# A change to a kernel

A Trainium2 kernel in raw Bass. Each change is traced through the code before it is run; then its result is given, and at the end why.

## The inputs

From the reference program:

~~~python
D_MODEL = 2048
BATCH = 1
SEQ = 256
DEPTH = 1
MIX_WIDTH = D_MODEL
RWKV_WIDTH = MIX_WIDTH // 2
RWKV_HEAD = 64
RWKV_HEADS = RWKV_WIDTH // RWKV_HEAD
DECAY_LORA = 64
AAA_LORA = 64
GATE_LORA = 160
RWKV_LN_EPS = 64e-5
ATT_WIDTH = MIX_WIDTH - RWKV_WIDTH
ATT_HEAD = 128
ATT_HEADS = ATT_WIDTH // ATT_HEAD
ATT_KV_HEADS = 2
IDX_HEADS = 16
IDX_HEAD = 64
TOPK_MAX = 256
Q_BLOCK = 128
ROPE_THETA = 500000.0
N_MEM = 256
CROSS_HEADS = 4
CROSS_HEAD = 128
D_FF = 4 * D_MODEL
NORM_EPS = 1e-5
RWKV_SPLITS = (RWKV_WIDTH, RWKV_WIDTH, RWKV_WIDTH, DECAY_LORA, AAA_LORA, GATE_LORA)
ATT_SPLITS = (ATT_WIDTH, ATT_KV_HEADS * ATT_HEAD, ATT_KV_HEADS * ATT_HEAD,
              IDX_HEADS * IDX_HEAD, IDX_HEAD, IDX_HEADS)
RWKV_COLS = sum(RWKV_SPLITS)
ATT_COLS = sum(ATT_SPLITS)
IN_COLS = RWKV_COLS + ATT_COLS
GRID_W = 64
CTX_LEN = 256
N_MIXERS = 3
N_MOD = 6
EPS = 1e-6
NEG_INF = -1e30
D_FF_2 = 5632
FFN_CONV = 3
CHUNK = 128
A_WIDTH = 2 * D_MODEL
A_GROUPS = 16
NA_HEADS = 16
def setup_inputs(seed=0):
    out = dict(first_inputs(seed))
    for name, value in second_inputs(seed + 1).items():
        if name != "x":
            out[name + "_2"] = value
    return out
def setup_inputs(seed=0):
    import zlib
    import numpy as np
    out = dict(_drawn_inputs(seed))
    spreads = {}
    factors = {'a0': 3.11,
     'k_k': 3.615,
     'lnx_w': 5.928,
     'lnx_b': 6.297,
     'norm_cross': 8.0,
     'norm_mem': 8.0,
     'norm_mlp': 7.546,
     'ffn_conv_b_2': 5.219}
    for name, (base, spread) in spreads.items():
        noise = np.random.default_rng([zlib.crc32(name.encode()), seed]).standard_normal(out[name].shape)
        drawn = base * np.exp(spread * noise) if base else spread * noise
        out[name] = jnp.asarray(drawn.astype(out[name].dtype))
    for name, factor in factors.items():
        out[name] = (out[name] * factor).astype(out[name].dtype)
    return out
~~~

## The kernel

This version passes the check below. Parts that the changes do not touch are left out, as marked.

~~~python
from contextlib import ExitStack
import numpy as np
import concourse.bass as bass
from concourse import mybir
F32 = mybir.dt.float32
F32R = mybir.dt.float32r
I32 = mybir.dt.int32
U8 = mybir.dt.uint8
ALU = mybir.AluOpType
ACT = mybir.ActivationFunctionType
AX_X = mybir.AxisListType.X
P = 128
T = 256
D = 2048
DC = D // P
HEAD = 64
RW = 1024
RWT = RW // P
CH = 64
FF2 = 5632
FF2C = FF2 // P
AWC = 4096 // P
RING = 4
SLOT = 1024
EPS_1 = 1e-5
EPS_2 = 1e-6
EPS_HEAD = 64e-5
THETA = 500000.0
ATT_SCALE = 128 ** -0.5
IDX_SCALE = 16 ** -0.5 * 64 ** -0.5
N_SEL = 64
ADA_MIX = 64
ADA_MLP = 64
W_IN = [8] * 12
MIX_OUT = [8] * 4
KV_CROSS = [8] * 2
Q_CROSS = [8]
O_CROSS = [2] * 4
MLP = [8] * 8
A_V = [8] * 8
A_UO = [8] * 8
FFN = [8] * 12
FFN_TAIL = [8] * 6 + [6] * 4
COL = {}
# ... lines 45 to 51 left out
NPAR = _n
T_R, T_K, T_V, T_Q, T_KA, T_VA, T_QI, T_LORA, T_KI = 0, 8, 16, 24, 32, 34, 36, 44, 47
NT = 48
TW = T + 1
C_ID, C_ONES, C_BLK1, C_BLK64, C_ROPE, C_ROPEI, C_DUP, C_DUPR = range(8)
class Steps:
    def __init__(self, sems, names):
        self.sems, self.names, self.next = sems, names.split(), [0] * len(sems)
    def wait(self, eng, g, i, name):
        eng.wait_ge(self.sems[g], len(self.names) * i + self.names.index(name) + 1)
    def done(self, ins, g, name):
        assert self.names[self.next[g]] == name, (self.names[self.next[g]], name)
        self.next[g] = (self.next[g] + 1) % len(self.names)
        ins.then_inc(self.sems[g], 1)
def make_mixers(nc, at, sem, A, K, e):
    proj, par, col, one, ps, ident, act_in = (e[x] for x in "proj par col one ps ident act_in".split())
# ... lines 68 to 70 left out
    def lane(name, shape, off, stride):
        return [at(f"{name}{g}", shape, off + g * stride) for g in lanes]
    W = 32 * K
# ... lines 74 to 119 left out
    def steps(name, names):
        return Steps([sem(f"{name}{g}") for g in lanes], names)
    RD = steps("rwkv_d", "r0 r k0 k v0 v kr kq ld cs cp km kv kk am k2 bp bo at rt b0 bt kt tb l0 l1 l2 l3 m0 x0 xt0 "
                         "m1 m2 xt1 x1 m3 xt2 x2 m4 xt3 x3 m5 xt4 x4 xt5 zw r2 mt1 mt2 n0 n1 n2 s2a s2b s3a s3b "
                         "ya yb yc yq ve vi yn yw yo yg lo")
    RA = steps("rwkv_a", "sg aa gg e1 e2 e3 root ta c1 c2 c3 c4 c5 za ac y1 vr hi")
    RT = steps("rwkv_t", "lora kn bs tr ll p0 p1 q1 p2 q2 p3 q3 p4 q4 p5 q5 w au ry mn s1 s2 yy mu va")
# ... lines 127 to 134 left out
    ID = steps("index_d", "t u q a0 a1 a2 a3")
    IA = steps("index_a", "rl0 rl1")
    IT = steps("index_t", "rope sc")
    JD = Steps([sem("sel_d")], "ki1 ki2 ki3 wi ka0 kb0 kc0 ka1 kb1 kc1 z cp " +
               " ".join(f"m{r}{b} r{r}{b}" for r in range(8) for b in range(2)) + " eq bi")
    JT = Steps([sem("sel_t")], "kd wt k0 k1")
    JA = Steps([sem("sel_a")], "s0 s1 s2 s3")
    JP = Steps([sem("sel_p")], "c0 c1 d0 d1")
    HD = Steps([sem("att_d")], "vf t0 u0 q0 vc t1 u1 q1 sm0 ma0 mb0 ng0 t2 u2 q2 sm1 ma1 mb1 ng1 rc0 na0 nb0 "
                               "t3 u3 q3 sm2 ma2 mb2 ng2 rc1 na1 nb1 lo0 sm3 ma3 mb3 ng3 rc2 na2 nb2 lo1 "
                               "rc3 na3 nb3 lo2 lo3")
    HA = Steps([sem("att_a")], "ea0 eb0 ea1 eb1 pc0 h0 ea2 eb2 pc1 h1 ea3 eb3 pc2 h2 pc3 h3")
    HT = Steps([sem("att_t")], "vt r0 r1 s0 r2 s1 pt0 o0 r3 s2 pt1 o1 s3 pt2 o2 pt3 o3")
    RWKV_ALL = len(RD.names) * 4
    def sync(sp):
        sp.wait_ge(e["xn_ready"], DC)
        with sp.Fori(0, ADA_MIX // 4) as i:
            for r in range(4):
                sp.wait_ge(mada_sum, 8 * i + 2 * r + 1)
                sp.dma_start(land[:, r, :], A["ada"][bass.ds(4 * i + r, 1), :, :].rearrange("a p c -> (a p) c"))\
                  .then_inc(mada_in[r], 16)
        sp.wait_ge(mada_sum, 7 + 2 * ADA_MIX)
        for q in range(4):
            sp.dma_start(e["h"][:, 4 * q:4 * q + 4, :], A["xT"][:, 4 * q:4 * q + 4, :]).then_inc(e["h_in"], 16)
        sp.wait_ge(mada_red, 5)
    def sync_attention(sp):
        for g in lanes:
            sp.wait_ge(RD.sems[g], RWKV_ALL)
        sp.dma_start(cm[:, :, :], A["const"][:, C_ROPE:C_ROPE + 4, :]).then_inc(cm_in, 16)
    def loads(act):
        act.dma_start(blk[:, :, :], A["const"][:, C_BLK1:C_BLK1 + 2, :]).then_inc(mk_in, 16)
        act.dma_start(mk[:, :, :], A["masks"]).then_inc(mk_in, 16)
# ... lines 167 to 191 left out
        def link(ins):
            ins.then_inc(tab_p, 1)
            k[0] += 1
            pool.wait_ge(tab_p, k[0])
# ... lines 196 to 304 left out
    def shifted(dve, dst, tile, mu, first, second):
        if isinstance(tile, int):
            now, before = proj[:, tile, 1:TW], proj[:, tile, 0:T]
        else:
            now, before = one(proj[:, bass.ds(tile, 1), 1:TW]), one(proj[:, bass.ds(tile, 1), 0:T])
        first(dve.tensor_tensor(dst, before, now, ALU.subtract))
        second(dve.scalar_tensor_tensor(dst, dst, mu, now, ALU.mult, ALU.add))
# ... lines 312 to 317 left out
        def link(ins):
            ins.then_inc(pre_d, 1)
            k[0] += 1
            dve.wait_ge(pre_d, k[0])
# ... lines 322 to 325 left out
            def do(g, name, ins, chain=True):
                RD.done(ins, g, name)
                if chain:
                    RD.wait(dve, g, i, name)
# ... lines 330 to 375 left out
            def level(g, lv):
                return dve.tensor_tensor(bt[g][:, :, :], lm[g][:, :, 0, :],
                                         mk[:, 4 + lv:5 + lv, :].to_broadcast([P, 4, P]), ALU.mult)
# ... lines 379 to 451 left out
        def jd(name, ins, chain=False):
            JD.done(ins, 0, name)
            if chain:
                JD.wait(dve, 0, 0, name)
# ... lines 456 to 501 left out
            def hd_(name, ins, chain=False):
                HD.done(ins, 0, name)
                if chain:
                    HD.wait(dve, 0, i, name)
            def rope(k):
                HT.wait(dve, 0, i, f"r{k}")
                q = one(proj[:, bass.ds(T_Q + 4 * i + k, 1), 1:TW])
                hd_(f"t{k}", dve.tensor_tensor(rt[k % 2][:, 0, :], ps[:, 4 * (k % 2), 0:T], tab[:, 1, :], ALU.mult))
                hd_(f"u{k}", dve.tensor_tensor(rt[k % 2][:, 1, :], q, tab[:, 0, :], ALU.mult), True)
                hd_(f"q{k}", dve.tensor_tensor(qs[k % 2][:, :], rt[k % 2][:, 0, :], rt[k % 2][:, 1, :], ALU.add))
# ... lines 512 to 686 left out
            def rope(k):
                if k >= 2:
                    HD.wait(pe, 0, i, f"t{k - 2}")
                HT.done(pe.matmul(ps[:, 4 * (k % 2), 0:T], cm[:, 0, :], one(proj[:, bass.ds(T_Q + 4 * i + k, 1), 1:TW]),
                                  start=True, stop=True), 0, f"r{k}")
# ... lines 692 to 719 left out
def schedule(loop, iters, lens, split, evac, primed=False, ahead=None, aside=None):
    S, R = sum(lens), RING + 1
    due, end = {}, 0
    for g, ln in enumerate(lens):
        end += ln
        for t in range(4):
            due.setdefault(max(R, end + 1 + (t * ln) // 8), []).append((g, t))
    assert max(due) < S + R
    for p in range(RING if primed else 0, R):
        split(0, p)
    def body(i, last):
        for p in range(R, S + R):
            if p < S:
                split(i, p)
            elif not last:
                split(i + 1, p - S)
            elif ahead and p - S < RING:
                ahead(0, p - S)
            for g, t in due.get(p, ()):
                evac(i, g, t)
            if aside:
                aside(p)
    loop(iters, body)
def looped(eng):
    def loop(iters, body):
        if iters > 1:
            with eng.Fori(0, iters - 1) as i:
                body(i, False)
        body(iters - 1, True)
    return loop
def staged(t, *stages):
    for s, f in enumerate(stages):
        if t >= s and f:
            f(t - s)
    if t == 3:
        for q in range(1, len(stages)):
            for s in range(q, len(stages)):
                if stages[s]:
                    stages[s](3 - (s - q))
class Lin:
    def __init__(self, n0, g0, lens, iters):
        self.n0, self.g0, self.lens, self.iters, self.S = n0, g0, lens, iters, sum(lens)
        self.ends = [sum(lens[:k + 1]) for k in range(len(lens))]
        assert n0 % RING == 0 and self.S % RING == 0 and (iters == 1 or len(lens) % 2 == 0)
    def slot(self, i, p):
        return self.n0 + i * self.S + p
    def group(self, i, g):
        return self.g0 + i * len(self.lens) + g
    def tile(self, i, g, t):
        return 4 * self.group(i, g) + t
    def bank(self, g, t):
        return 4 * ((self.g0 + g) % 2) + t
def build(nc, A, out):
    ctx = ExitStack()
    def sem(name):
        return ctx.enter_context(nc.semaphore(name))
    def sems(names):
        return [sem(x) for x in names.split()]
    base = (nc.sbuf_base + 31) // 32 * 32
    room = nc.sbuf_usable_end - base - 32
    nc.alloc_sbuf_tensor("arena", [P, room], U8)
    K = 1024
    def at(name, shape, off, dt=F32, end=None):
        size = 4
        for d in shape[1:]:
            size *= d
        assert off + size <= (room if end is None else end), (name, off, size)
        return nc.alloc_sbuf_tensor_at(name, shape, dt, offset=base + off)
    O_RAW, O_HI, O_LO, O_XN, O_ACT, O_P = 16 * K, 32 * K, 48 * K, 64 * K, 96 * K, 128 * K
    O_KV = O_P + (NT * TW * 4 + 31) // 32 * 32
    O_ADA = O_KV + 8 * K
    O_PAR = O_ADA + 8 * K
    O_TMP = O_PAR + (NPAR * 4 + 31) // 32 * 32
# ... lines 793 to 803 left out
    tt = at("tt", [P, 4, T], O_TMP + 4 * K)
# ... lines 805 to 808 left out
    ones = at("ones", [P, P], O_TMP + 10 * K + 512)
    mod = at("mod", [P, 96 + 2 * DC], O_TMP + 11 * K)
    silu_c = at("silu_c", [P, DC], O_TMP + 11 * K + 512)
    zero = at("zero", [P, 1], O_TMP + 11 * K + 576)
    ada = at("ada", [P, 16, 512], O_P)
    memx = at("memx", [P, DC, T], O_KV)
    sqm = at("sqm", [P, 4, T], O_P)
    ssm = at("ssm", [P, T], O_P + 4 * K)
# ... lines 817 to 831 left out
    yc = at("yc", [P, 4, T], O_P + 8 * K)
    fin = at("fin", [P, DC, T], O_P + 16 * K)
    ps = ctx.enter_context(nc.psum_tensor("ps", [P, 8, 512], F32))
    def col(name, j=0, n=1):
        c = COL[name] + j
        return par[:, bass.ds(c, n)] if not isinstance(c, int) else par[:, c:c + n]
    def one(x):
        return x.rearrange("p a c -> p (a c)")
    L, n, g = {}, 0, 0
    for name, it, lens in [("w_in", 6, [8, 8]), ("mix_out", 1, [8] * 4), ("kv", 1, [8, 8]), ("q", 1, [8]),
                           ("o", 1, [2] * 4), ("mlp", 4, [8] * 8), ("a_v", 4, [8, 8]), ("a_uo", 2, [8] * 8),
                           ("ffn", 2, [8] * 12), ("ffn_tail", 1, [8] * 6 + [6] * 4)]:
        L[name] = Lin(n, g, lens, it)
        n += it * sum(lens)
        g += it * len(lens)
    NSLOT = n
    MEM_AT, CROSS_AT = 18, 11
    AHEAD = {"mix_out": "kv", "kv": "q", "q": "o", "o": "mlp", "mlp": "a_v", "a_v": "a_uo", "a_uo": "ffn",
             "ffn": "ffn_tail"}
    w_landed = [sem(f"w_landed{r}") for r in range(RING)]
    adaq_landed = [sem(f"adaq_landed{r}") for r in range(2)]
    ada_landed = [sem(f"ada_landed{r}") for r in range(2)]
    hi_done, lo_done, slot_used, tile_done, hl_done, evac_done = sems(
        "hi_done lo_done slot_used tile_done hl_done evac_done")
    ada_sum, adaq_w, adaq_sum, ada_red, mod_done = sems("ada_sum adaq_w adaq_sum ada_red mod_done")
    par_in, h_in, const_in, mem_in, mix_in, out_in = sems("par_in h_in const_in mem_in mix_in out_in")
    sq_done, ss_done, stat_done, rt_done, rs_done, rstd_done = sems(
        "sq_done ss_done stat_done rt_done rs_done rstd_done")
    rs2_done, xp_done, xh_done, xn_ready = sems("rs2_done xp_done xh_done xn_ready")
    h_sum, r_done, ah_done, ai_ready, g_done, v_done = sems("h_sum r_done ah_done ai_ready g_done v_done")
    cols_zero, silu_done, h_normed, fin_done = sems("cols_zero silu_done h_normed fin_done")
    x_t, x_a, x_d = sems("x_t x_a x_d")
    m_t, m_a, m_d = sems("m_t m_a m_d")
    y_done, y_sum, s_done, pads = sems("y_done y_sum s_done pads")
    NORM = {nm: k for k, nm in enumerate(["mix", "mem", "cross", "mlp", "final", "g0", "av", "g1", "out"])}
    SQ, k = {}, 0
    for nm, c in [("mix", 16), ("mem", 16), ("cross", 16), ("mlp", 16), ("final", 32), ("av", 32), ("g1", 16),
                  ("out", 16)]:
        SQ[nm] = (k, k + c)
        k += c
    XP = {nm: 16 * k for k, nm in enumerate(["mix", "mem", "cross", "mlp", "g0", "g1"])}
    HS = {"mix_out": (0, "cross"), "o": (16, "mlp"), "mlp": (32, "final"), "a_uo": (96, "g1"),
          "ffn": (128, "out"), "ffn_tail": (160, "out")}
    SQ_AT = {"mix_out": SQ["cross"][0], "o": SQ["mlp"][0], "mlp": SQ["final"][0], "a_uo": SQ["g1"][0],
             "ffn": SQ["out"][0], "ffn_tail": SQ["out"][0]}
    def sums_h(nm, i):
        return nm != "ffn" and isinstance(i, int) and i == L[nm].iters - 1
    AI = {"mlp": 0, "a_uo": 64, "ffn": 96, "ffn_tail": 128}
    def apart(eng):
        eng.nop(nofuse=True)
    mixer = make_mixers(nc, at, sem, A, K, dict(O_HI=O_HI, O_ACT=O_ACT, O_KV=O_KV, proj=proj, par=par,
                                                col=col, one=one, ps=ps, ident=ident, act_in=act_in,
                                                evac_done=evac_done, apart=apart, memx=memx, mem_in=mem_in, h=h, h_in=h_in,
                                                ones=ones, silu_c=silu_c, silu_done=silu_done, mod=mod,
                                                mod_done=mod_done, xn_ready=xn_ready, O_RAW=O_RAW, par_in=par_in,
                                                O_HL=O_TMP,
                                                p_done=8 + 4 * 12))
    stat_bank = {nm: L[ph].bank(0, 0) for nm, ph in [("mix", "w_in"),
                                                     ("mlp", "mlp"), ("final", "a_v"), ("g0", "a_v"), ("av", "a_uo"),
                                                     ("g1", "ffn")]}
    stat_bank["mem"], stat_bank["cross"] = L["mix_out"].bank(2, 0), L["kv"].bank(1, 0)
    stat_bank["out"] = L["ffn_tail"].bank(10, 0)
    norm_after = {"mlp": L["mlp"].g0, "final": L["a_v"].g0,
                  "g0": L["a_v"].g0, "av": L["a_uo"].g0, "g1": L["ffn"].g0, "out": L["ffn_tail"].g0 + 10}
    ada_bank = stat_bank["final"] + 1
    FT = {"ffn": 0, "ffn_tail": 64}
    FC = {"ffn": 0, "ffn_tail": 32}
    def tile_wait(eng, lin, i, g, t):
        if t < 3:
            eng.wait_ge(tile_done, 3 * lin.group(i, g) + t + 1)
        else:
            eng.wait_ge(slot_used, lin.slot(i, lin.ends[g]) + RING)
    XT = Steps([x_t], "vt0 vt1 s0 s1 pt0 o0 s2 pt1 o1 s3 pt2 o2 pt3 o3")
    XA = Steps([x_a], "v0 e00 e01 e10 e11 pc0 h0 e20 e21 pc1 h1 e30 e31 pc2 h2 pc3 h3")
    XD = Steps([x_d], "v1 sm0 mx0 ng0 sm1 mx1 ng1 rc0 na0 nb0 sm2 mx2 ng2 rc1 na1 nb1 lo0 sm3 mx3 ng3 rc2 na2 nb2 lo1 "
# ... lines 907 to 958 left out
        def scores(k):
            if k >= 2:
                XD.wait(pe, 0, 0, f"sm{k - 2}")
            for b in range(2):
                ins = pe.matmul(ps[:, 4 * (k % 2), b * T:(b + 1) * T], qx[:, k, b * P:(b + 1) * P], kv[:, k, :],
                                start=True, stop=True)
            XT.done(ins, 0, f"s{k}")
# ... lines 966 to 986 left out
    ML = range(4)
    scaled, turn, turned, mixed, shaped = (sems(" ".join(f"{x}{r}" for r in ML))
                                           for x in ("scaled", "turn", "turned", "mixed", "shaped"))
    def mixing_scalar(act):
        with act.Fori(0, 4) as i:
            for r in ML:
                act.wait_ge(turn[r], i + 1)
                act.activation(vtok[r][:, :, :], ps[:, 2 * r, :].rearrange("p (a b) -> p a b", a=4), ACT.Copy)\
                   .then_inc(turned[r], 1)
    def mixing_vector(dve):
        def scale(i, r):
            if not (isinstance(i, int) and i == 0):
                dve.wait_ge(turn[r], i)
            v = vmix[:, 2 * r:2 * r + 2, :] if isinstance(i, int) else vmix[:, bass.ds(8 * i + 2 * r, 2), :]
            v = vmix[:, 8 * i + 2 * r:8 * i + 2 * r + 2, :] if isinstance(i, int) else v
            dve.tensor_tensor(vstat[r][:, :, :], v, rstd[:, :].unsqueeze(1).to_broadcast([P, 2, T]), ALU.mult)\
               .then_inc(scaled[r], 1)
        def shape(i, r):
            dve.wait_ge(mixed[r], i + 1)
            for q in range(2):
                dve.scalar_tensor_tensor(
                    vmix[:, bass.ds(8 * i + 2 * r + q, 1), :].rearrange("p a (n t) -> p (a n) t", n=2),
                    ps[:, 2 * r + 1, q * T:(q + 1) * T].rearrange("p (n t) -> p n t", n=2),
                    col("g_v", 8 * i + 2 * r + q),
                    bsb[:, bass.ds(4 * i + r, 1), :].to_broadcast([P, 2, P]), ALU.mult, ALU.add).then_inc(shaped[r], 1)
        for r in ML:
            dve.sem_inc(shaped[r], 2)
        for r in ML:
            scale(0, r)
# ... lines 1016 to 1023 left out
    def mixing_tensor(pe):
        def transpose(i, r):
            pe.wait_ge(scaled[r], i + 1)
            for q in range(2):
                for c in range(2):
                    ins = pe.transpose(ps[:, 2 * r, (2 * q + c) * P:(2 * q + c + 1) * P],
                                       vstat[r][:, q, c * P:(c + 1) * P], ident[:, :])
            ins.then_inc(turn[r], 1)
        def mix(i, r):
            pe.wait_ge(shaped[r], 2 * i + 2)
            pe.wait_ge(turned[r], i + 1)
            for q in range(4):
                ins = pe.matmul(ps[:, 2 * r + 1, q * P:(q + 1) * P], vtok[r][:, q, :],
                                one(wst[:, bass.ds(4 * i + r, 1), :]), start=True, stop=True)
            ins.then_inc(mixed[r], 1)
        for r in ML:
            transpose(0, r)
        with pe.Fori(0, 3) as i:
            for r in ML:
                mix(i, r)
                transpose(i + 1, r)
        for r in ML:
            mix(3, r)
    block = ctx.enter_context(nc.Block())
    @block.sync
    def _(sp):
        for q in range(4):
            sp.dma_start(h[:, 4 * q:4 * q + 4, :], A["xT"][:, 4 * q:4 * q + 4, :]).then_inc(h_in, 16)
        def load(n, r):
            sp.wait_ge(lo_done, n + 1)
            sp.dma_start(raw[:, r, :], A["stream"][bass.ds(n, 1), :, :].rearrange("a p c -> (a p) c"))\
              .then_inc(w_landed[r], 16)
        def load_ada(m, r):
            sp.wait_ge(ada_sum, 2 * m + 1)
            sp.dma_start(adaw[:, r, :], A["ada"][bass.ds(ADA_MIX + m, 1), :, :].rearrange("a p c -> (a p) c"))\
              .then_inc(ada_landed[r], 16)
        def load_adaq(m, r):
            sp.wait_ge(adaq_sum, 2 * m + 1)
            sp.dma_start(adaq[:, r, :], A["ada"][bass.ds(ADA_MIX + ADA_MLP + m, 1), :, :].rearrange("a p c -> (a p) c"))\
              .then_inc(adaq_landed[r], 16)
        def stream(n0, n1):
            with sp.Fori(0, (n1 - n0) // 4) as q:
                for r in range(4):
                    load(n0 + 4 * q + r, r)
        first = L["mix_out"].n0
        stream(0, first)
        mixer["sync"](sp)
        for r in range(RING):
            load(first + r, r)
        mixer["sync_attention"](sp)
        sp.wait_ge(mixer["lo"], mixer["lo_all"])
        stream(first + 4, L["mlp"].n0)
        with sp.Fori(0, L["mlp"].S * L["mlp"].iters // 8) as q:
            for r in range(8):
                if r % 4 == 0:
                    load_ada(2 * q + r // 4, r // 4)
                if r % 4 == 2:
                    load_adaq(2 * q + r // 4, r // 4)
                load(L["mlp"].n0 + 8 * q + r, r % 4)
        stream(L["a_v"].n0, NSLOT)
        for q in range(4):
            sp.wait_ge(fin_done, 4 * q + 4)
            sp.dma_start(out[:, 4 * q:4 * q + 4, :], fin[:, 4 * q:4 * q + 4, :]).then_inc(out_in, 16)
        sp.wait_ge(out_in, 64)
    @block.gpsimd
    def _(pool):
        pool.memset(proj[:, :, 0:1], 0.0).then_inc(cols_zero, 1)
        pool.memset(zero[:, :], 0.0).then_inc(cols_zero, 1)
        def sum_squares(nm, part=None):
            n0 = SQ[nm][0]
            if NORM[nm] > 0 and nm != "mem":
                pool.wait_ge(stat_done, 1 if nm == "cross" else NORM[nm])
            for m in range(*SQ[nm]) if part is None else part:
                q, two = m - n0, nm == "final"
                pool.wait_ge(sq_done, m + 1)
                if m:
                    pool.wait_ge(ss_done, m)
                acc, new, first = (ssm, sqm[:, q % 4, :], q == 0) if nm == "mem" else (ss, tt[:, q % 4, :], q == 0)
                if two:
                    acc, new, first = (sg, tg[:, q // 2 % 4, :], q == 1) if q % 2 else (ss, tt[:, q // 2 % 4, :], q == 0)
                if first:
                    pool.tensor_copy(acc[:, :], new).then_inc(ss_done, 1)
                else:
                    pool.tensor_tensor(acc[:, :], acc[:, :], new, ALU.add).then_inc(ss_done, 1)
        def modulation(i, m):
            a, n, w = 2 * i + m // 8 + 8, 16 * i + m, adaq[:, m % 2, :].rearrange("p (c f) -> p c f", c=2)
            s = silu_c[:, 2 * (m % 8):2 * (m % 8) + 2].unsqueeze(2).to_broadcast([P, 2, 512])
            dst = ada[:, a, :] if isinstance(a, int) else one(ada[:, bass.ds(a, 1), :])
            pool.wait_ge(adaq_landed[m % 2], 128 * i + 16 * (m // 2) + 16)
            pool.tensor_tensor(w, w, s, ALU.mult).then_inc(adaq_w, 1)
            for c in range(2):
                if c == 0:
                    pool.wait_ge(adaq_w, n + 1)
                if m % 8 or c:
                    pool.wait_ge(adaq_sum, 2 * n + c + 3)
                apart(pool)
                ins = pool.tensor_tensor(dst, dst, w[:, c, :], ALU.add) if m % 8 or c else pool.tensor_copy(dst, w[:, c, :])
                ins.then_inc(adaq_sum, 1)
        sum_squares("mix")
        mixer["gpsimd"](pool)
        for nm in ("mem", "cross", "mlp"):
            sum_squares(nm)
        pool.sem_inc(adaq_sum, 3)
        with pool.Fori(0, 3) as i:
            for m in range(16):
                modulation(i, m)
        for m in range(16):
            if m in (11, 13, 15):
                sum_squares("final", range(SQ["final"][0] + 4 * (m - 11), SQ["final"][0] + 4 * (m - 9)))
            modulation(3, m)
        sum_squares("final", range(SQ["final"][0] + 24, SQ["final"][1]))
        for nm in ("av", "g1", "out"):
            sum_squares(nm)
    @block.scalar
    def _(act):
        act.dma_start(par[:, :], A["par"]).then_inc(par_in, 16)
        act.dma_start(ident[:, :], A["const"][:, C_ID, :]).then_inc(const_in, 16)
        act.dma_start(ones[:, :], A["const"][:, C_ONES, :]).then_inc(const_in, 16)
        mixer["loads"](act)
        loop = looped(act)
        def split(lin):
            def f(i, p):
                r = p % RING
                act.wait_ge(w_landed[r], 16 * (lin.n0 // 4 + i * (lin.S // 4) + p // 4 + 1))
                act.wait_ge(slot_used, lin.slot(i, p) + 1)
                act.activation(whi[:, r, :], raw[:, r, :], ACT.Copy).then_inc(hi_done, 1)
            return f
        def half(lin, i, g, t):
            tile_wait(act, lin, i, g, t)
            act.wait_ge(evac_done, lin.tile(i, g, t) + 5)
            act.activation(hl[:, t, :], ps[:, lin.bank(g, t), T:2 * T], ACT.Copy).then_inc(hl_done, 1)
        def squares(src, dst, n0, chunks=range(DC)):
            for j in chunks:
                if j >= 4:
                    act.wait_ge(ss_done, n0 + j - 3)
                act.activation(dst[:, j % 4, :], src[:, j, :], ACT.Square).then_inc(sq_done, 1)
        def norm(nm):
            y, x = (nx[:, 1, :], nx[:, 0, :]) if nm in ("mem", "cross") else (root, half_x)
            act.wait_ge(rt_done, NORM[nm] + 1)
            act.activation(y, x, ACT.Sqrt, scale=-2.0).then_inc(rs_done, 1)
        def prepare(nm, shift=None, chunks=range(DC)):
            dst, x = act_in if nm == "cross" else xn, sqm if nm == "mem" else tt
            for j in chunks:
                act.wait_ge(xp_done, XP[nm] + j + 1)
                b = zero[:, :] if shift is None else mod[:, shift + j:shift + j + 1]
                act.activation(dst[:, j, 0:T], x[:, j % 4, :], ACT.Identity, bias=b).then_inc(xh_done, 1)
        def residual(nm, i, down):
            def f(g):
                def q(t):
                    if not sums_h(nm, i):
                        return
                    j = 4 * (g - down) + t
                    act.wait_ge(h_sum, HS[nm][0] + 16 * i + j + 1)
                    act.activation(tt[:, t, :], h[:, j, :], ACT.Square).then_inc(sq_done, 1)
                    if nm == "mlp":
                        if j >= 4:
                            act.wait_ge(ss_done, SQ_AT[nm] + 2 * (j - 4) + 2)
                        act.activation(tg[:, t, :], h[:, j, :], ACT.Square, scale=col("norm_final", j)).then_inc(sq_done, 1)
                return q
            return f
        def high(nm, i, m):
            act.wait_ge(r_done, AI[nm] + 16 * i + m + 1)
            act.activation(act_in[:, m, 0:T], tt[:, m % 4, :], ACT.Copy).then_inc(ah_done, 1)
        def run(nm, evac, aside=None):
            lin = L[nm]
            schedule(loop, lin.iters, lin.lens, split(lin), lambda i, g, t: evac(lin, i, g, t),
                     nm in AHEAD.values(), split(L[AHEAD[nm]]) if nm in AHEAD else None, aside)
        act.wait_ge(h_in, 64)
        squares(h, tt, 0)
        act.wait_ge(par_in, 16)
        act.wait_ge(cols_zero, 2)
        act.activation(silu_c[:, :], col("c", 0, DC), ACT.Silu).then_inc(silu_done, 1)
        norm("mix")
        prepare("mix")
        run("w_in", half)
        mixer["scalar"](act)
        act.wait_ge(mixer["lo"], mixer["lo_all"])
        def mem_norm(p):
            if p < 9:
                squares(memx, sqm, SQ["mem"][0], range(4 * (p - 5), 4 * (p - 4)))
            if p == MEM_AT:
                norm("mem")
            if MEM_AT + 1 < p <= MEM_AT + 1 + DC:
                prepare("mem", None, [p - MEM_AT - 2])
        act.wait_ge(mem_in, 16)
        run("mix_out", lambda lin, i, g, t: staged(t, lambda t: half(lin, i, g, t), residual("mix_out", i, 0)(g)),
            mem_norm)
        def cross_norm(p):
            if p == CROSS_AT:
                norm("cross")
            if CROSS_AT + 1 < p <= CROSS_AT + 1 + DC // 2:
                prepare("cross", None, range(2 * (p - CROSS_AT - 2), 2 * (p - CROSS_AT - 1)))
        run("kv", half, cross_norm)
# ... lines 1217 to 1221 left out
        def mlp(lin, i, g, t):
            if g < 4:
                staged(t, lambda t: half(lin, i, g, t), lambda t: high("mlp", i, 4 * g + t))
            else:
                staged(t, lambda t: half(lin, i, g, t), residual("mlp", i, 4)(g))
# ... lines 1227 to 1233 left out
        def a_v(lin, i, g, t):
            def gelu(t):
                m = 8 * i + 4 * g + t
                act.wait_ge(evac_done, lin.tile(i, g, t) + 9)
                apart(act)
                act.activation(one(vmix[:, bass.ds(m, 1), :]), tt[:, t, :], ACT.Gelu_apprx_tanh).then_inc(v_done, 1)
                act.wait_ge(v_done, m + 1)
                apart(act)
                act.activation(tt[:, t, :], one(vmix[:, bass.ds(m, 1), :]), ACT.Square).then_inc(sq_done, 1)
            staged(t, lambda t: half(lin, i, g, t), gelu)
        run("a_v", a_v)
        norm("av")
        mixing_scalar(act)
        def a_uo(lin, i, g, t):
            def gelu(t):
                act.wait_ge(evac_done, lin.tile(i, g, t) + 9)
                act.activation(tt[:, t, :], tt[:, t, :], ACT.Gelu_apprx_tanh).then_inc(g_done, 1)
            if g < 4:
                staged(t, lambda t: half(lin, i, g, t), gelu, lambda t: high("a_uo", i, 4 * g + t))
            else:
                staged(t, lambda t: half(lin, i, g, t), residual("a_uo", i, 4)(g))
# ... lines 1255 to 1257 left out
        def ffn(nm, up):
            def f(lin, i, g, t):
# ... lines 1260 to 1262 left out
                def middle(t):
                    act.wait_ge(evac_done, lin.tile(i, g, t) + 9)
                    apart(act)
                    a = FC[nm] + 16 * i + 2 * g + t % 2
                    c = COL["conv"] + 8 * a + 4 * (t // 2)
                    w = lambda q: par[:, c + q:c + q + 1] if isinstance(c, int) else par[:, bass.ds(c + q, 1)]
                    act.activation(yc[:, t, :], zc[:, t, 1:T + 1], ACT.Identity, bias=w(3), scale=w(1))\
                       .then_inc(y_done, 1)
                def gate(t):
                    if t < 2:
                        act.wait_ge(y_sum, 2 * (k4 + t) + 2)
                        act.activation(yc[:, t, :], yc[:, t, :], ACT.Silu).then_inc(s_done, 1)
                def hi(t):
                    if t >= 2:
                        high(nm, i, 2 * g + t - 2)
# ... lines 1278 to 1283 left out
    def _(dve):
# ... lines 1285 to 1287 left out
        loop = looped(dve)
        def split(lin):
            def f(i, p):
                r = p % RING
                n = lin.slot(i, p)
                dve.wait_ge(hi_done, n + 1)
                dve.tensor_tensor(wlo[:, r, :], raw[:, r, :], whi[:, r, :].bitcast(F32), ALU.subtract)\
                   .then_inc(lo_done, 1)
                if lin is L["mlp"] and p % 4 == 3:
                    sum_ada(i, p // 4)
            return f
# ... lines 1299 to 1311 left out
        def add(lin, i, g, t, dst):
            dve.wait_ge(hl_done, lin.tile(i, g, t) + 1)
            dve.tensor_tensor(dst, ps[:, lin.bank(g, t), 0:T], hl[:, t, :], ALU.add).then_inc(evac_done, 1)
        def norm(nm, eps, width=D):
            dve.wait_ge(stat_done, NORM[nm] + (2 if nm == "final" else 1))
            b = stat_bank[nm]
            if nm in norm_after:
                dve.wait_ge(evac_done, 8 + 4 * norm_after[nm])
            m = [4 * NORM[nm] + (nm not in ("mix", "mem", "cross", "mlp", "final"))]
            y = rstd[:, :] if nm != "g0" else rstd2
            half_x, root = (nx[:, 0, :], nx[:, 1, :]) if nm in ("mem", "cross") else (hl[:, 0, :], hl[:, 1, :])
            def link(ins):
                ins.then_inc(rstd_done, 1)
                m[0] += 1
                dve.wait_ge(rstd_done, m[0])
            if nm == "g0":
                m[0] -= 1
                link(dve.tensor_tensor(root, rstd[:, :], rstd[:, :], ALU.mult))
                dve.tensor_tensor(half_x, ps[:, b, T:2 * T], root, ALU.mult).then_inc(rs2_done, 1)
                dve.wait_ge(rs2_done, 1)
                dve.tensor_scalar(half_x, half_x, -0.5 / width, -0.5 * eps, ALU.mult, ALU.add).then_inc(rt_done, 1)
            else:
                dve.tensor_scalar(half_x, ps[:, b, 0:T], -0.5 / width, -0.5 * eps, ALU.mult, ALU.add).then_inc(rt_done, 1)
            dve.wait_ge(rs_done, NORM[nm] + 1)
            link(dve.reciprocal(y, root))
            link(dve.tensor_tensor(root, y, y, ALU.mult))
            link(dve.tensor_tensor(root, root, half_x, ALU.mult))
            link(dve.scalar_tensor_tensor(y, root, 1.5, y, ALU.add, ALU.mult))
        def prepare(nm, src, gain, shift=None, chunks=range(DC)):
            dst, x = act_in if nm == "cross" else xn, sqm if nm == "mem" else tt
            def low(j):
                dve.wait_ge(xh_done, XP[nm] + j + 1)
                s = zero[:, :] if shift is None else mod[:, shift + j:shift + j + 1]
                dve.scalar_tensor_tensor(dst[:, j, T:2 * T], x[:, j % 4, :], s, dst[:, j, 0:T].bitcast(F32),
                                         ALU.add, ALU.subtract).then_inc(xn_ready, 1)
            for j in chunks:
                r = rstd[:, :]
                if nm == "g0":
                    dve.scalar_tensor_tensor(h[:, j, :], h[:, j, :], col("norm_final", j), rstd[:, :], ALU.mult, ALU.mult)\
                       .then_inc(h_normed, 1)
                    dve.wait_ge(h_normed, j + 1)
                    r = rstd2
                if j >= 4:
                    dve.wait_ge(xn_ready, XP[nm] + j - 3)
                dve.scalar_tensor_tensor(x[:, j % 4, :], src[:, j, :], gain(j), r, ALU.mult, ALU.mult)\
                   .then_inc(xp_done, 1)
                if j:
                    low(j - 1)
            if j == DC - 1:
                low(j)
        def residual(nm, i, down, gate=None):
            def f(g):
                def q(t):
                    m = 4 * (g - down) + t
                    if not sums_h(nm, i):
                        dve.wait_ge(ss_done, SQ_AT[nm])
                    elif nm == "mlp":
                        dve.wait_ge(ss_done, SQ_AT[nm] + max(0, 2 * (m - 4) + 2))
                    else:
                        dve.wait_ge(ss_done, SQ_AT[nm] + max(0, m - 3))
                    add(L[nm], i, g, t, tt[:, t, :])
                    dve.wait_ge(evac_done, L[nm].tile(i, g, t) + 9)
                    if gate is None:
                        ins = dve.tensor_tensor(h[:, m, :], h[:, m, :], tt[:, t, :], ALU.add)
                    else:
                        ins = dve.scalar_tensor_tensor(h[:, m, :], tt[:, t, :], mod[:, gate + m:gate + m + 1],
                                                       h[:, m, :], ALU.mult, ALU.add)
                    ins.then_inc(h_sum, 1)
                return q
            return f
        def low(nm, i, m):
            dve.wait_ge(ah_done, AI[nm] + 16 * i + m + 1)
            dve.tensor_tensor(act_in[:, m, T:2 * T], tt[:, m % 4, :], act_in[:, m, 0:T].bitcast(F32), ALU.subtract)\
               .then_inc(ai_ready, 1)
        def run(nm, evac, aside=None):
            lin = L[nm]
            schedule(loop, lin.iters, lin.lens, split(lin), lambda i, g, t: evac(lin, i, g, t),
                     nm in AHEAD.values(), split(L[AHEAD[nm]]) if nm in AHEAD else None, aside)
        dve.wait_ge(h_in, 64)
        dve.wait_ge(par_in, 16)
        norm("mix", EPS_1)
        prepare("mix", h, lambda j: col("norm_mix", j))
        dve.wait_ge(silu_done, 1)
        dve.wait_ge(cols_zero, 2)
        run("w_in", lambda lin, i, g, t: add(lin, i, g, t, one(proj[:, bass.ds(8 * i + 4 * g + t, 1), 1:TW])
                                             if not isinstance(i, int) else proj[:, 8 * i + 4 * g + t, 1:TW]))
        mixer["vector"](dve)
        dve.wait_ge(mem_in, 16)
        dve.wait_ge(h_in, 128)
        def mem_norm(p):
            if p == MEM_AT:
                norm("mem", EPS_1)
            if MEM_AT < p <= MEM_AT + DC:
                prepare("mem", memx, lambda j: col("norm_mem", j), None, [p - MEM_AT - 1])
        run("mix_out", lambda lin, i, g, t: residual("mix_out", i, 0)(g)(t), mem_norm)
        def cross_norm(p):
            if p == CROSS_AT:
                norm("cross", EPS_1)
            if CROSS_AT < p <= CROSS_AT + DC // 2:
                prepare("cross", h, lambda j: col("norm_cross", j), None,
                        range(2 * (p - CROSS_AT - 1), 2 * (p - CROSS_AT)))
# ... lines 1413 to 1419 left out
        def mlp(lin, i, g, t):
            def up(t):
                m = 4 * g + t
                dve.wait_ge(ss_done, SQ_AT["mlp"])
                add(lin, i, g, t, tt[:, t, :])
                dve.wait_ge(evac_done, lin.tile(i, g, t) + 9)
                dve.scalar_tensor_tensor(tt[:, t, :], tt[:, t, :], 0.0, tt[:, t, :], ALU.max, ALU.mult)\
                   .then_inc(r_done, 1)
            if g < 4:
                staged(t, up, lambda t: low("mlp", i, 4 * g + t))
            else:
                residual("mlp", i, 4)(g)(t)
# ... lines 1432 to 1435 left out
        for q, nm in ((16, "norm_g0"), (64, "norm_g1")):
            dst = 96 if q == 16 else 96 + DC
            dve.scalar_tensor_tensor(mod[:, dst:dst + DC], mod[:, q:q + DC], 1.0, col(nm, 0, DC), ALU.add, ALU.mult)\
               .then_inc(mod_done, 1)
        norm("final", EPS_1)
# ... lines 1441 to 1443 left out
        def a_v(lin, i, g, t):
            dve.wait_ge(ss_done, SQ["av"][0] + 8 * i + 4 * g + t - 3)
            add(lin, i, g, t, tt[:, t, :])
        run("a_v", a_v)
# ... lines 1448 to 1451 left out
        def a_uo(lin, i, g, t):
            def u(t):
                dve.wait_ge(ss_done, SQ_AT["a_uo"])
                add(lin, i, g, t, tt[:, t, :])
            def times_s(t):
                m = 4 * g + t
                dve.wait_ge(g_done, 16 * i + m + 1)
                v = vmix[:, 16 * i + m, :] if isinstance(i, int) else one(vmix[:, bass.ds(16 * i + m, 1), :])
                dve.tensor_tensor(tt[:, t, :], tt[:, t, :], v, ALU.mult).then_inc(r_done, 1)
            if g < 4:
                staged(t, u, times_s, lambda t: low("a_uo", i, 4 * g + t))
# ... lines 1463 to 1470 left out
        def ffn(nm, up):
            def f(lin, i, g, t):
# ... lines 1473 to 1475 left out
                def z(t):
                    add(lin, i, g, t, zc[:, t, 1:T + 1])
                def taps(t):
                    a = FC[nm] + 16 * i + 2 * g + t % 2
                    c = COL["conv"] + 8 * a + 4 * (t // 2)
                    w = lambda q: par[:, c + q:c + q + 1] if isinstance(c, int) else par[:, bass.ds(c + q, 1)]
                    dve.wait_ge(y_done, k4 + t + 1)
                    dve.scalar_tensor_tensor(yc[:, t, :], zc[:, t, 0:T], w(0), yc[:, t, :], ALU.mult, ALU.add)\
                       .then_inc(y_sum, 1)
                    dve.wait_ge(y_sum, 2 * (k4 + t) + 1)
                    dve.scalar_tensor_tensor(yc[:, t, :], zc[:, t, 2:T + 2], w(2), yc[:, t, :], ALU.mult, ALU.add)\
                       .then_inc(y_sum, 1)
                def product(t):
                    if t >= 2:
                        m = 2 * g + t - 2
                        dve.wait_ge(ss_done, SQ_AT[nm])
                        dve.wait_ge(s_done, (2 * (len(lin.lens) - 4) * i + FT[nm] // 2) + 2 * g + t - 1)
                        dve.wait_ge(y_sum, 2 * (k4 + t) + 2)
                        dve.tensor_tensor(tt[:, m % 4, :], yc[:, t - 2, :], yc[:, t, :], ALU.mult).then_inc(r_done, 1)
                def lo(t):
                    if t >= 2:
                        low(nm, i, 2 * g + t - 2)
# ... lines 1498 to 1506 left out
    def _(pe):
        pe.sem_inc(slot_used, RING)
        def group(lin, i, g, x, ready, aside=None):
            p0 = lin.ends[g] - lin.lens[g]
            for s in range(lin.lens[g]):
                r = (p0 + s) % RING
                if aside:
                    aside(g, s)
                pe.wait_ge(lo_done, lin.slot(i, p0 + s) + 1 + RING)
                for c in range(2):
                    kc = 2 * s + c
# ... lines 1518 to 1520 left out
                    for t in range(4):
                        if first:
                            pe.wait_ge(evac_done, lin.tile(i, g, t) + 1)
# ... lines 1524 to 1532 left out
                ins.then_inc(slot_used, 1)
        def run(nm, x, ready, aside=None):
            lin = L[nm]
            def body(i, _):
                for g in range(len(lin.lens)):
                    xx, rd = (x(g), ready(i, g)) if callable(x) else (x, ready)
                    group(lin, i, g, xx, rd, aside)
            if lin.iters > 1:
                with pe.Fori(0, lin.iters) as i:
                    body(i, False)
            else:
                body(0, True)
        def stat(nm, after=None):
            b = stat_bank[nm]
            pe.wait_ge(ss_done, SQ[nm][1])
            if after is not None:
                pe.wait_ge(evac_done, 4 * after + 1)
            pe.matmul(ps[:, b, 0:T], ones[:, :], (ssm if nm == "mem" else ss)[:, :], start=True, stop=True).then_inc(stat_done, 1)
        pe.wait_ge(const_in, 32)
        stat("mix")
        run("w_in", xn, (xn_ready, XP["mix"]))
        mixer["tensor"](pe)
        pe.wait_ge(mixer["lo"], mixer["lo_all"])
        def mem_norm(g, s):
            if (g, s) == (1, 6):
                stat("mem", L["mix_out"].group(0, 2))
            if (g, s) == (2, 0):
                pe.wait_ge(rt_done, NORM["mem"] + 1)
        run("mix_out", act_in, None, mem_norm)
        def cross_norm(g, s):
            if (g, s) == (0, 6):
                stat("cross", L["kv"].group(0, 1))
            if (g, s) == (1, 0):
                pe.wait_ge(rt_done, NORM["cross"] + 1)
        run("kv", xn, (xn_ready, XP["mem"]), cross_norm)
        run("q", act_in, (xn_ready, XP["cross"]))
        pe.wait_ge(evac_done, 8 + 4 * L["o"].g0)
        cross_tensor(pe)
        XD.wait(pe, 0, 0, "lo3")
        run("o", act_in, None)
        stat("mlp", L["mlp"].g0)
        run("mlp", lambda g: xn if g < 4 else act_in,
            lambda i, g: {0: (xn_ready, XP["mlp"]), 4: (ai_ready, AI["mlp"] + 16 * i)}.get(g))
# ... lines 1576 to 1578 left out
        for a in range(16):
            for t in range(4):
                ins = pe.matmul(ps[:, ada_bank, 4 * a + t:4 * a + t + 1], ada[:, a, t * P:(t + 1) * P], ones[:, 0:1],
                                start=True, stop=True)
        ins.then_inc(ada_red, 1)
        stat("final", L["a_v"].g0)
        pe.matmul(ps[:, stat_bank["final"], T:2 * T], ones[:, :], sg[:, :], start=True, stop=True).then_inc(stat_done, 1)
        run("a_v", xn, (xn_ready, XP["g0"]))
        stat("av", L["a_uo"].g0)
        pe.wait_ge(mix_in, 32)
        pe.wait_ge(evac_done, 8 + 4 * L["a_uo"].g0)
# ... lines 1590 to 1601 left out
def _chunks(v):
    return np.asarray(v, np.float32).reshape(-1, P).T
def _slots(w, groups):
    rows = w.shape[0]
    outs = []
    for cols in groups:
        parts = [w[:, a:b] if b > a else np.zeros((rows, a - b), w.dtype) for a, b in cols]
        g = np.concatenate(parts, 1) if len(parts) > 1 else parts[0]
        assert g.shape[1] == 512, g.shape
        outs.append(g.reshape(rows // 256, 2, P, 512).transpose(0, 2, 1, 3).reshape(rows // 256, P, SLOT))
    return outs
def _plain(w, c0=0, n=None, r0=0, r1=None):
    n = w.shape[1] if n is None else n
    return _slots(w[r0:r1], [[(c, c + 512)] for c in range(c0, c0 + n, 512)])
def _arrays(x):
    f = {k: np.asarray(v) for k, v in x.items()}
    w_in = f["w_in"][0]
# ... lines 1619 to 1644 left out
    def put(name, v, j=0):
        par[:, COL[name] + j:COL[name] + j + v.shape[1]] = v
# ... lines 1647 to 1703 left out
def kernel(**inputs):
    import concourse.bacc as bacc
    from concourse.bass_utils import run_bass_kernel_spmd
    nc = bacc.Bacc("TRN2", target_bir_lowering=False, num_devices=1)
    arrays = _arrays(inputs)
    A = {k: nc.dram_tensor(f"in_{k}", v.shape, mybir.dt.from_np(v.dtype), kind="ExternalInput").ap()
         for k, v in arrays.items()}
    out = nc.dram_tensor("out", (P, DC, T), F32, kind="ExternalOutput").ap()
    build(nc, A, out)
    r = run_bass_kernel_spmd(nc, [{f"in_{k}": v for k, v in arrays.items()}], core_ids=[0])
    got = r.results[0]["out"]
    return np.ascontiguousarray(got.transpose(1, 0, 2).reshape(D, T).T)[None]
~~~

## The check

Each version is built for the chip and then run in the instruction-level simulator with its race detector on. The run must end, and the outputs must be finite and agree with the reference within bounds. A version can fail by a data race, a semaphore race, a deadlock, NaN or inf, wrong values, a read of memory that it has not written, or a refusal by the build. The simulator fills memory that was never written with NaN and refuses most reads of bytes that still belong to an earlier tile.

## Change 1, to the kernel above

~~~diff
--- before.py
+++ after.py
@@ -1093,6 +1093,9 @@
             n0 = SQ[nm][0]
             if NORM[nm] > 0 and nm != "mem":
                 pool.wait_ge(stat_done, 1 if nm == "cross" else NORM[nm])
+            if nm == "mem":
+                pool.wait_ge(stat_done, 1)
+                pool.sem_inc(ss_done, 1)
             for m in range(*SQ[nm]) if part is None else part:
                 q, two = m - n0, nm == "final"
                 pool.wait_ge(sq_done, m + 1)
@@ -1119,7 +1122,6 @@
                 apart(pool)
                 ins = pool.tensor_tensor(dst, dst, w[:, c, :], ALU.add) if m % 8 or c else pool.tensor_copy(dst, w[:, c, :])
                 ins.then_inc(adaq_sum, 1)
-        sum_squares("mix")
         mixer["gpsimd"](pool)
         for nm in ("mem", "cross", "mlp"):
             sum_squares(nm)
@@ -1187,9 +1189,12 @@
         def run(nm, evac, aside=None):
             lin = L[nm]
             schedule(loop, lin.iters, lin.lens, split(lin), lambda i, g, t: evac(lin, i, g, t),
-                     nm in AHEAD.values(), split(L[AHEAD[nm]]) if nm in AHEAD else None, aside)
-        act.wait_ge(h_in, 64)
-        squares(h, tt, 0)
+                     nm == "w_in" or nm in AHEAD.values(), split(L[AHEAD[nm]]) if nm in AHEAD else None, aside)
+        for q in range(4):
+            act.wait_ge(h_in, 16 * (q + 1))
+            squares(h, tt, 0, range(4 * q, 4 * q + 4))
+        for p in range(RING):
+            split(L["w_in"])(0, p)
         act.wait_ge(par_in, 16)
         act.wait_ge(cols_zero, 2)
         act.activation(silu_c[:, :], col("c", 0, DC), ACT.Silu).then_inc(silu_done, 1)
@@ -1386,9 +1391,11 @@
         def run(nm, evac, aside=None):
             lin = L[nm]
             schedule(loop, lin.iters, lin.lens, split(lin), lambda i, g, t: evac(lin, i, g, t),
-                     nm in AHEAD.values(), split(L[AHEAD[nm]]) if nm in AHEAD else None, aside)
+                     nm == "w_in" or nm in AHEAD.values(), split(L[AHEAD[nm]]) if nm in AHEAD else None, aside)
         dve.wait_ge(h_in, 64)
         dve.wait_ge(par_in, 16)
+        for p in range(RING):
+            split(L["w_in"])(0, p)
         norm("mix", EPS_1)
         prepare("mix", h, lambda j: col("norm_mix", j))
         dve.wait_ge(silu_done, 1)
@@ -1549,7 +1556,10 @@
                 pe.wait_ge(evac_done, 4 * after + 1)
             pe.matmul(ps[:, b, 0:T], ones[:, :], (ssm if nm == "mem" else ss)[:, :], start=True, stop=True).then_inc(stat_done, 1)
         pe.wait_ge(const_in, 32)
-        stat("mix")
+        for j in range(DC):
+            pe.wait_ge(sq_done, j + 1)
+            pe.matmul(ps[:, stat_bank["mix"], 0:T], ones[:, :], tt[:, j % 4, :], start=j == 0, stop=j == DC - 1)\
+              .then_inc(stat_done if j == DC - 1 else ss_done, 1)
         run("w_in", xn, (xn_ready, XP["mix"]))
         mixer["tensor"](pe)
         pe.wait_ge(mixer["lo"], mixer["lo_all"])
~~~

### Trace

1. The hunks, in order.
   - `sum_squares`: for "mem", a wait on `stat_done` 1 and a `sem_inc` of `ss_done`.
   - gpsimd: `sum_squares("mix")` is gone, so `mixer["gpsimd"]` starts after two memsets.
   - scalar: `run` treats "w_in" as primed; the single `h_in` wait of 64 becomes waits of 16, 32, 48 and 64, each before four squares; four `split` calls come ahead of the silu.
   - vector: "w_in" is primed and four `split` calls come before `norm("mix")`.
   - tensor: `stat("mix")` becomes 16 accumulating matmuls of `tt` slots into bank `stat_bank["mix"]`, 15 of them incrementing `ss_done` and the last incrementing `stat_done`.

2. Does the count on `ss_done` still reach 16 for "mix"? The old pool loop gave 16. Now j = 0..14 give 15, and j = 15 goes to `stat_done`. The pool adds one after `pool.wait_ge(stat_done, 1)`, making 16. The "mem" loop starts at m = 16 with `pool.wait_ge(ss_done, m)`, which 16 meets. `stat("mem")` still waits 32, and `residual("mix_out")` waits 32 and up. The total matches the old constants.

3. Can the pool's extra increment meet another wait early? It follows `stat_done` 1, the completion of matmul 15. Matmuls complete in program order according to the Trainium skill's tensor-engine page, so the 15 PE increments precede it. The scalar waits of 1..12 were passed before `sq_done` reached 16, on which matmul 15 waits. This part is ordered.

4. Is `tt` reused safely? Square j writes `dst[:, j % 4, :]`; for j = 4 it waits `ss_done` 1, for j = 9 it waits 6, for j = 15 it waits 12. Each means matmul j-4 is finished. In the other direction, the matmul waits `sq_done` j+1, an increment made only by the scalar engine's completed squares. The vector engine's `prepare("mix")` writes `tt` only after `norm` waits `stat_done` 1, when all matmuls are done. This closes.

5. Is the accumulation legal? `stat_bank["mix"]` is `L["w_in"].bank(0, 0)`, 4*(0%2)+0 = bank 0, with 256 fp32 columns. `start=j == 0` clears the bits on the first matmul, and nothing else is issued on PE between. `ones` and `tt` are fp32 in SBUF, the same kinds of operand as the old matmul of `ones` and `ss`. The sum over chunks and partitions is the same quantity. The next matmul into bank 0 is in "w_in"; its input is ready through `xn_ready`, which follows the vector read of bank 0. No collision shows.

6. Does anything still read `ss` from "mix"? The "cross" sum starts with `tensor_copy` at q == 0, so no stale or unwritten `ss` is read. `ssm` is likewise copied first.

7. Could the early `mixer["gpsimd"]` lose an ordering? The removed loop waited on `sq_done` up to 16, which carried the `h_in` landing and the scalar engine's reads of `h` and writes of `tt`. The ADA landing in the mixer is still guarded by `sp.wait_ge(e["xn_ready"], DC)`. Most pool lines of the mixer are left out and are not guessed at.

8. Do the early splits deadlock? Scalar split p = 0..3 waits `w_landed[p]` 16 and `slot_used` p+1, met by `pe.sem_inc(slot_used, RING)`. Loads 0..3 wait `lo_done` 1..4; the credit that must supply these sits in left-out vector lines ahead of the change. The vector split waits `hi_done` 1..4, which follows the squares; those need only PE matmuls and `const_in`. The vector engine then does `norm("mix")`, on which the scalar engine waits later. There is no cycle. With priming, `schedule` starts at p = 4, so slots 0..3 are split once on each engine, and `hi_done` and `lo_done` counts are unchanged.

9. What do the staged waits on `h_in` prove? The sync engine issues, with no wait between,
   `sp.dma_start(h[:, 4 * q:4 * q + 4, :], ...).then_inc(h_in, 16)` for q = 0..3, all four on one semaphore. The scalar engine now does `act.wait_ge(h_in, 16 * (q + 1))` and reads `h[:, 0:4]` after 16.
   A DMA's 16 is up to sixteen separate +1 writes, one per DMA engine. The DMA page of the Trainium skill states that completion is not FIFO per issuing engine, and that with two DMAs in flight on one semaphore a wait for 16*(k+1) can pass before DMA k has landed, because later DMAs' early increments fill the count.

10. Trace of that: engine 0 may post its +1 for q = 0 and for q = 1 while engine 5 has posted none. The count of 16 then contains increments from q = 1, and some partitions of chunks 0..3 have not landed. Square 0 reads `h[:, 0, :]` regardless. The same holds at 32 and 48; only 64, all increments together, is sound. The old wait of 64 was of that sound kind, as are `const_in` 32 and `out_in` 64; the weight ring avoids the matter with `w_landed[r]`, one semaphore per slot.

11. Does another line order q = 0 before q = 1? The sync engine's loop holds no wait, and no separate semaphore exists per quarter. The vector engine still waits 64, which protects only its own reads. The suspicion stands: the wait of 16 can be met by different increments, and the squares' reads of `h` are unordered with the DMA writes behind it.

12. Weighing. The arithmetic, `ss_done` totals, `tt` reuse, bank 0 and the early splits all close. The remaining fault is the partial waits on `h_in` with four transfers in flight; it is met at the very start of the scalar stream and would be reported as a semaphore race, with the data race on `h` as the same fault seen through memory. A pass is possible only if the detector treats one queue's DMAs as completing in order. The forecast is a semaphore race.

Verdict before the run: it fails with a semaphore race (chance of passing: 13 in 100).

### Result

The version failed with a semaphore race.

~~~text
SemaphoreRace: Activation (I-1722) waits for semaphore $120 h_in >= 16, which can be met by SP (I-172) (incremented it to 16) and also by SP (I-175) (incremented it to 64): on hardware the wait may pass after either.
~~~

## Trying a fix

Steps 9 to 11 found this fault. The Activation wait `h_in >= 16` can be met by SP I-172, which brought the count to 16, or by I-175, which brought it to 64. Each quarter that is waited for separately needs its own semaphore. That keeps all four transfers in flight, which a wait between them would not.

~~~diff
--- before.py
+++ after.py
@@ -856,4 +856,5 @@
     ada_sum, adaq_w, adaq_sum, ada_red, mod_done = sems("ada_sum adaq_w adaq_sum ada_red mod_done")
     par_in, h_in, const_in, mem_in, mix_in, out_in = sems("par_in h_in const_in mem_in mix_in out_in")
+    h_part = [sem(f"h_part{q}") for q in range(3)] + [h_in]
     sq_done, ss_done, stat_done, rt_done, rs_done, rstd_done = sems(
         "sq_done ss_done stat_done rt_done rs_done rstd_done")
@@ -1049,5 +1050,5 @@
     def _(sp):
         for q in range(4):
-            sp.dma_start(h[:, 4 * q:4 * q + 4, :], A["xT"][:, 4 * q:4 * q + 4, :]).then_inc(h_in, 16)
+            sp.dma_start(h[:, 4 * q:4 * q + 4, :], A["xT"][:, 4 * q:4 * q + 4, :]).then_inc(h_part[q], 16)
         def load(n, r):
             sp.wait_ge(lo_done, n + 1)
@@ -1192,5 +1193,5 @@
                      nm == "w_in" or nm in AHEAD.values(), split(L[AHEAD[nm]]) if nm in AHEAD else None, aside)
         for q in range(4):
-            act.wait_ge(h_in, 16 * (q + 1))
+            act.wait_ge(h_part[q], 16)
             squares(h, tt, 0, range(4 * q, 4 * q + 4))
         for p in range(RING):
@@ -1393,5 +1394,6 @@
             schedule(loop, lin.iters, lin.lens, split(lin), lambda i, g, t: evac(lin, i, g, t),
                      nm == "w_in" or nm in AHEAD.values(), split(L[AHEAD[nm]]) if nm in AHEAD else None, aside)
-        dve.wait_ge(h_in, 64)
+        for q in range(4):
+            dve.wait_ge(h_part[q], 16)
         dve.wait_ge(par_in, 16)
         for p in range(RING):
@@ -1405,5 +1407,5 @@
         mixer["vector"](dve)
         dve.wait_ge(mem_in, 16)
-        dve.wait_ge(h_in, 128)
+        dve.wait_ge(h_in, 80)
         def mem_norm(p):
             if p == MEM_AT:
~~~

Each staged wait now counts one transfer's full 16. The mixer's reload adds 64 to `h_in`, so the vector wait of 128 becomes 80. Those increments follow `xn_ready` at DC, hence follow the early reads. The risks are a left-out wait on the old `h_in` totals, three more semaphores, and memory that the mixer's pool code, now started earlier, may touch in left-out lines. A pass is more likely than not. Chance of passing: 74 in 100.

The patched version passed the check.

The run confirms that with one semaphore per quarter the staged squares pass, and that `h_in` at 80 fits the reload; it was not run on a chip. The patch cures the fault: all four transfers stay in flight, no order is added and no part of the change is given up. The forecast's doubts about left-out `h_in` waits, semaphore room and the mixer's pool code did not come true in this check. No other printed place needs mending.

## Why change 1 failed

The deciding rule is on the DMA page of the Trainium skill: when several DMAs are issued on one semaphore with no wait between, a wait for 16*(k+1) can pass before DMA k has landed, unless it is a wait for the full count of all of them. Before the change the scalar engine waited once, for 64, which needs every increment of all four loads.

A chip could be harmed: that page reports stale partitions measured on trn2 from such sharing.

The trace in hindsight. The forecast was right, and steps 9 to 11 decided it. The message names the wait for 16; those for 32 and 48 follow from the same rule and are not named. The counts recheck: 15 increments from the matmuls plus one from the pool give 16, and the scalar engine's `ss_done` waits run from 1 to 12 for j = 4 to 15. One clause of step 8 is too narrow: the squares need not "only PE matmuls and `const_in`" but also the `h_in` waits of this change, whose loads wait on nothing, so its finding of no cycle stands. Step 7 left the pool's mixer lines open and step 8 leaned on a credit in left-out vector lines; the patched version keeps both the shortened pool start and the early splits, which settles those doubts for the simulator only.

To carry over. When one wait for the total of several DMAs is split into waits for partial counts, check whether those DMAs are in flight together on one semaphore. If so, give each part that is waited for alone its own semaphore, or issue the later DMAs only after the earlier wait is met, which costs the overlap.
